# A change to a kernel

A Trainium2 kernel in raw Bass. Each change is traced through the code before it is run; then its result is given, and at the end why.

## The inputs

From the reference program:

~~~python
D_MODEL = 1024
BATCH = 1
SEQ = 512
DEPTH = 2
CTX_LEN = 256
GRID_W = 64
Q_BLOCK = 128
ROPE_THETA = 10000.0
EPS = 1e-6
HEAD_DIM = 64
N_BRANCH = 4
BRANCH_WIDTH = 4 * HEAD_DIM
MLA_HEADS = 4
MLA_Q_LORA = 192
MLA_KV_LORA = 128
MLA_NOPE = 64
MLA_ROPE = 32
MLA_V = 64
MLA_QK = MLA_NOPE + MLA_ROPE
NA_HEADS = 4
NA_ROWS = 8
NA_COLS = 16
DIFF_HEADS = 4
DIFF_DIM = 32
GQA_HEADS = 4
GQA_KV_HEADS = 2
D_FF = 4 * D_MODEL
SPLIT_SIZES = (MLA_Q_LORA, MLA_KV_LORA, MLA_ROPE,
               3 * NA_HEADS * HEAD_DIM,
               3 * DIFF_HEADS * 2 * DIFF_DIM,
               (GQA_HEADS + 2 * GQA_KV_HEADS) * HEAD_DIM,
               N_BRANCH * D_MODEL)
IN_COLS = sum(SPLIT_SIZES)
kernel_name = 'hybrid_gated_branch_dit_block'
_drawn_inputs = setup_inputs
def setup_inputs(seed: int = 0) -> dict:
    key = jax.random.key(seed)
    k = jax.random.split(key, 31)
    L, D = DEPTH, D_MODEL
    def nrm(i, shape, scale):
        return scale * jax.random.normal(k[i], shape, jnp.float32)
    def gain(i, shape):
        return 1.0 + nrm(i, shape, 0.1)
    return {
        'x': nrm(0, (BATCH, SEQ, D), 1.0),
        'c': nrm(1, (BATCH, D), 1.0),
        'ctx': nrm(2, (BATCH, CTX_LEN, D), 1.0),
        'c_ctx': nrm(3, (D,), 1.0),
        'w_ada': nrm(4, (L, D, 6 * D), 0.5 * D ** -0.5),
        'b_ada': nrm(5, (L, 6 * D), 0.02),
        'g_norm1': gain(6, (L, D)),
        'g_norm2': gain(7, (L, D)),
        'w_in': nrm(8, (L, D, IN_COLS), D ** -0.5),
        'g_mla_qa': gain(9, (L, MLA_Q_LORA)),
        'w_mla_uq': nrm(10, (L, MLA_Q_LORA, MLA_HEADS * MLA_QK), MLA_Q_LORA ** -0.5),
        'g_mla_kva': gain(11, (L, MLA_KV_LORA)),
        'w_mla_ukv': nrm(12, (L, MLA_KV_LORA, MLA_HEADS * (MLA_NOPE + MLA_V)), MLA_KV_LORA ** -0.5),
        'g_mla_q': gain(13, (L, MLA_QK)),
        'g_mla_k': gain(14, (L, MLA_QK)),
        'g_na_q': gain(15, (L, HEAD_DIM)),
        'g_na_k': gain(16, (L, HEAD_DIM)),
        'na_rpb': nrm(17, (L, NA_HEADS, 2 * NA_ROWS - 1, 2 * NA_COLS - 1), 0.02),
        'g_diff_q': gain(18, (L, DIFF_DIM)),
        'g_diff_k': gain(19, (L, DIFF_DIM)),
        'diff_lq1': nrm(20, (L, DIFF_DIM), 0.1),
        'diff_lk1': nrm(21, (L, DIFF_DIM), 0.1),
        'diff_lq2': nrm(22, (L, DIFF_DIM), 0.1),
        'diff_lk2': nrm(23, (L, DIFF_DIM), 0.1),
        'g_diff_sub': gain(24, (L, 2 * DIFF_DIM)),
        'g_gqa_q': gain(25, (L, HEAD_DIM)),
        'g_gqa_k': gain(26, (L, HEAD_DIM)),
        'w_branch': nrm(27, (L, N_BRANCH, BRANCH_WIDTH, D), BRANCH_WIDTH ** -0.5),
        'w_out': nrm(28, (L, D, D), D ** -0.5),
        'w_up': nrm(29, (L, D, D_FF), D ** -0.5),
        'w_down': nrm(30, (L, D_FF, D), D_FF ** -0.5),
    }
def setup_inputs(seed=0):
    import zlib
    import numpy as np
    out = dict(_drawn_inputs(seed))
    spreads = {}
    factors = {'g_norm1': 3.587,
     'g_mla_qa': 8.0,
     'g_mla_kva': 8.0,
     'g_mla_q': 8.0,
     'g_mla_k': 8.0,
     'g_na_q': 8.0,
     'g_na_k': 8.0,
     'na_rpb': 8.0,
     'g_diff_q': 8.0,
     'g_diff_k': 8.0,
     'diff_lq1': 8.0,
     'diff_lk1': 8.0,
     'diff_lq2': 8.0,
     'diff_lk2': 8.0,
     'g_diff_sub': 3.187,
     'g_gqa_q': 8.0,
     'g_gqa_k': 8.0}
    for name, (base, spread) in spreads.items():
        noise = np.random.default_rng([zlib.crc32(name.encode()), seed]).standard_normal(out[name].shape)
        drawn = base * np.exp(spread * noise) if base else spread * noise
        out[name] = __import__('jax').numpy.asarray(drawn.astype(out[name].dtype))
    for name, factor in factors.items():
        out[name] = (out[name] * factor).astype(out[name].dtype)
    return out
~~~

## The kernel

This version passes the check below. Parts that the changes do not touch are left out, as marked.

~~~python
import math
from contextlib import ExitStack
import numpy as np
import concourse.bass as bass
from concourse import mybir
D, DEPTH, S, C = 1024, 2, 512, 256
T = S + C
P = 128
KT = D // P
GW, GR = 64, S // 64
HD, NH = 64, 4
QL, KVL, RD, NOPE, QK = 192, 128, 32, 64, 96
DD = 32
EPS = 1e-6
NEG = -1.0e30
GQA_ORDER = (0, 2, 1, 3)
NT, NTL = T // P, S // P
ZG = 480
NKVG, NQG = 3, 2
ZC = ZG * (NKVG + NQG)
CQ, NAQ, DQ, GQ, CKV, KR, NAK, NAV, DK, DV, GK, GV = np.cumsum(
    [0, 192, 256, 256, 256, 128, 32, 256, 256, 256, 256, 128]).tolist()
MLO = NAK
NZ, NP4, NO, NM = 20, 32, 8, 64
NCH = NZ + NP4 + NO + NM
SLOTS = 4
WMAX = 10 * P
ADA0 = 16
ADAN = 48
# ... lines 30 to 35 left out
SM = _o
def na_tiles(i):
    return list(range(max(i - 1, 0), min(i + 2, NTL)))
NA_KIND = [0, 1, 1, 2]
NA_TAB = [(0, 256), (256, 384), (640, 256)]
NA_SRC = [128, 0, 0]
def program(nc, a, out):
    f32, f32r = mybir.dt.float32, mybir.dt.float32r
    ALU, ACT, AX = mybir.AluOpType, mybir.ActivationFunctionType, mybir.AxisListType
    ctx = ExitStack()
    with ctx:
        sem = lambda name: ctx.enter_context(nc.semaphore(name))
        persistent = lambda name, shape, dt=f32: ctx.enter_context(nc.sbuf_tensor(name, shape, dt))
        x_sb = persistent("x_sb", [P, KT, T])
# ... lines 50 to 54 left out
        rstd = persistent("rstd", [P, T])
# ... lines 56 to 63 left out
        mod = persistent("mod", [P, DEPTH, ADAN, 2])
        nscale = persistent("nscale", [P, DEPTH, 2, KT, 2])
        neglam = persistent("neglam", [P, 1])
        lam_t = persistent("lam_t", [P, 4])
        lam_p = persistent("lam_p", [P, 2, DD])
        ss_m = persistent("ss_m", [P, 60])
        row_mask = persistent("row_mask", [P, 6])
        nmax = persistent("nmax", [P, 8, 2, 2])
        rsum = persistent("rsum", [P, 8, 2, 2])
        rinv = persistent("rinv", [P, 8, 2])
        KB = 1024
        Z_END = NT * ZC * 4
        F1 = Z_END
        Y0 = F1 + 2 * KT * T * 4
        A0 = (nc.sbuf_usable_end - (Y0 + 25 * KB)) // 64 * 64
        assert nc.sbuf_base <= A0
        at = lambda name, off, shape, dt=f32: nc.alloc_sbuf_tensor_at(name, shape, dt, offset=A0 + off)
        z = at("z", 0, [P, NT, ZC])
        act0 = at("act0", 0, [P, 2, KT, T], f32r)
        act1 = at("act1", F1, [P, 2, KT, T], f32r)
        ada_init = at("ada_init", 0, [P, ADA0, KT * P])
        ada_acc0 = at("ada_acc0", Y0 + 6 * KB, [P, 2, KT * P])
        sig = at("sig", 48 * KB, [P, 2, T])
        y_sb = at("y_sb", Y0, [P, KT, T])
        n_a = at("n_a", Y0, [P, 2, T])
        n_b = at("n_b", Y0 + 6 * KB, [P, 2, T])
        r_sb = at("r_sb", Y0, [P, 2, T])
        q_sb = at("q_sb", Y0 + 6 * KB, [P, 2, T])
        tmp_z = [at("tmp_z0", Y0, [P, NT, 256]), at("tmp_z1", Y0 + 6 * KB, [P, NT, 256])]
        ss_z = at("ss_z", Y0 + 12 * KB, [P, 256])
        ukv_sb = at("ukv_sb", Y0 + 13 * KB, [P, 512])
        uq_sb = at("uq_sb", Y0 + 15 * KB, [P, 2, 384])
        rope_sb = at("rope_sb", Y0 + 18 * KB, [P, NTL, 192])
        small = at("small", Y0 + 21 * KB, [P, SM])
        A_ = F1
        cT = at("cT", A_ + 9 * KB, [P, 3, T])
        mlaq = at("mlaq", A_ + 24 * KB, [P, NT, 384])
        mlak = at("mlak", A_ + 33 * KB, [P, NT, 384])
        mlav = at("mlav", A_ + 42 * KB, [P, NT, 256])
        QT = at("QT", A_, [P, 2, T])
        KTr = at("KTr", A_ + 6 * KB, [P, 4, T])
        QTm = at("QTm", A_, [P, 4, T])
        KTm = at("KTm", A_ + 12 * KB, [P, 4, T])
        na_T = at("na_T", A_ + 18 * KB, [P, NH, 384])
        na_tab = ada_w[:, 0, :]
        na_mask = at("na_mask", Y0 + 13 * KB, [P, 896])
        Pp = [at("Pp0", Y0, [P, T]), at("Pp1", Y0 + 3 * KB, [P, T])]
        Pq = [at("Pq0", A_ + 18 * KB, [P, T]), at("Pq1", A_ + 21 * KB, [P, T])]
        PTs = at("PTs", Y0 + 6 * KB, [P, 2, T])
        ps = ctx.enter_context(nc.psum_tensor("ps", [P, 8, 512], f32))
# ... lines 114 to 120 left out
        w_ready = sem("w_ready")
        w_used = sem("w_used")
# ... lines 123 to 133 left out
        std_ready, normed, modded, h_ready = sem("std_ready"), sem("normed"), sem("modded"), sem("h_ready")
# ... lines 135 to 144 left out
        bank_free = sem("bank_free")
# ... lines 146 to 161 left out
        PREP = [("cq", CQ, 1, 192, "qa", True, 0, 0), ("naq", NAQ, 4, 64, "nq", True, 0, 0),
# ... lines 163 to 165 left out
        NB = 2
# ... lines 167 to 177 left out
        BR = ("na", "diff0", "diff1", "gqa", "mla")
        HEADS = {"na": range(NH), "diff0": (0, 1), "diff1": (2, 3), "gqa": range(NH), "mla": range(NH)}
        PIECES = {"up": 3, "na": 4, "diff0": 3, "diff1": 3, "gqa": 4, "mla": 8}
        is_diff = lambda b: b.startswith("diff")
        TILE_ORDER = ((0, 4, 1, 5, 2, 3), (0, 1, 2, 3))
# ... lines 183 to 185 left out
        def unit_base(l, b):
            u = m = 0
            for k in range(DEPTH):
                for c in BR:
                    if (k, c) == (l, b):
                        return u, m
                    u += len(units[k][c])
                    m += len(units[k][c]) * nmaps[c]
        def piece_base(l, b, parity=None):
            count = lambda c: PIECES[c] if parity is None else (PIECES[c] + 1 - parity) // 2
            order = ("up",) + BR
            return (sum(count(c) for c in order) * l + sum(count(c) for c in order[:order.index(b)]))
        def key_tiles(b, t):
            if t >= NTL:
                return list(range(NTL, NT))
            return (na_tiles(t) if b == "na" else list(range(NTL))) + list(range(NTL, NT))
        def branch_view(b):
            return {"na": ((z, NAQ), (z, NAK), (z, NAV)), "diff0": ((z, DQ), (z, DK), (z, DV)),
                    "diff1": ((z, DQ + 128), (z, DK + 128), (z, DV)),
                    "gqa": ((z, GQ), (z, GK), (z, GV)), "mla": ((mlaq, 0), (mlak, 0), (mlav, 0))}[b]
        def up_pieces(l):
            return [(z, col, w, n, [(cT[0:w, i, :], None)]) for i, (col, w, n) in
                    enumerate(((CQ, P, ntq(l)), (CQ + P, 64, ntq(l)), (CKV, P, NT)))]
        def pieces(l, b):
            (qs, q0), (ks, k0), _ = branch_view(b)
            if b == "mla":
                return ([(qs, q0 + 96 * h, 96, ntq(l), [(QTm[0:96, h, :], None)]) for h in range(4)]
                        + [(ks, k0 + 96 * h, 96, NT, [(KTm[0:96, h, :], None)]) for h in range(4)])
            nq = 1 if is_diff(b) else 2
            per, m0 = (4, 2) if is_diff(b) else (2, 0)
            parts = {"na": ((0, (0, 1)), (1, (0, 1))), "gqa": ((0, (0,)), (0, (1,)))}.get(b, ((0, (0, 1)), (0, (2, 3))))
            return ([(qs, q0 + 128 * j, 128, ntq(l), [(QT[:, j, :], None)]) for j in range(nq)]
                    + [(ks, k0 + 128 * j, 128, NT, [(KTr[:, per * j + i, :], row_mask[:, m0 + i:m0 + i + 1])
                                                    for i in kept]) for j, kept in parts])
        def o_dest(b, h, t):
            if b == "gqa":
                h = GQA_ORDER[h]
            c0 = {"na": NAQ, "diff0": DQ, "diff1": DQ, "gqa": GQ, "mla": MLO}[b] + 64 * h
            return z[:, t, c0:c0 + 64]
        def qk_operands(b, h, mp, t):
            q = slice(t * P, t * P + P)
            if b == "mla":
                return QTm[0:96, h, q], KTm[0:96, h, :]
            if is_diff(b):
                return QT[:, 0, q], KTr[:, (h % 2) * 2 + mp, :]
            if b == "na":
                return QT[:, h // 2, q], KTr[:, h, :]
            return QT[:, h // 2, q], KTr[:, h % 2, :]
        def v_slice(b, h, kt):
            (vs, v0) = branch_view(b)[2]
            hv = h % 2 if b == "gqa" else h
            return vs[:, kt, v0 + 64 * hv:v0 + 64 * hv + 64]
        S_BANK = [0, 2]
        PT_BANK, O_BANK = 4, 6
        ZBANKS = 6
        NSTEP = NP4 + NO + NM
# ... lines 242 to 245 left out
        ADA_STEPS = (1, 3, 5, 9, 11, 13)
        LAST_PHASE = 1 + 4 * DEPTH
        n_up = lambda l: up_base(l) + len(up_list(l))
        ROOT_UNIT = (18, 13)
# ... lines 250 to 252 left out
        PH = {"pe": pe_phase, "act": act_phase, "dve": dve_phase}
        def barrier(eng, me):
            eng.drain().then_inc(PH[me], 1)
            phase[me] += 1
            for other in PH:
                if other != me:
                    eng.wait_ge(PH[other], phase[me])
        CH0 = lambda l: l * NCH
        def scale_rows(e, link, src, c0, heads, d, nt, ss, g):
            v = src[:, 0:nt, c0:c0 + heads * d].rearrange("p t (h d) -> p t h d", d=d)
            link(e.tensor_tensor(v, v, ss.unsqueeze(3).to_broadcast([P, nt, heads, d]), ALU.mult))
            o, w = GO[g]
            gb = small[:, o:o + w].unsqueeze(1).unsqueeze(1).to_broadcast([P, nt, heads, d])
            link(e.tensor_tensor(v, v, gb, ALU.mult))
        def rope(e, link, src, c0, heads, stride, d, tab, tmp):
            n, s0 = d // 4, c0 - (stride - d)
            v = src[:, 0:NTL, s0:s0 + heads * stride].rearrange("p t (h s) -> p t h s", s=stride)[:, :, :, stride - d:stride]
            w = tmp.rearrange("p t (h d) -> p t h d", d=d)
            for q in range(4):
                o = q ^ 1
                sin = rope_sb[:, :, tab + d + q * n:tab + d + (q + 1) * n].unsqueeze(2).to_broadcast([P, NTL, heads, n])
                ins = e.tensor_tensor(w[:, :, :, q * n:(q + 1) * n], v[:, :, :, o * n:(o + 1) * n], sin, ALU.mult)
            link(ins)
            cos = rope_sb[:, :, tab:tab + d].unsqueeze(2).to_broadcast([P, NTL, heads, d])
            link(e.tensor_tensor(v, v, cos, ALU.mult))
            link(e.tensor_tensor(v, v, w, ALU.add))
        @block.sync
        def _(sp):
            for dst, src in ((c_sb, a["cT"]), (b_sb, a["b_ada"]), (gn_sb, a["gn"]), (ident, a["ident"])):
                sp.dma_start(dst[:], src).then_inc(const_in, 16)
            for j in (2, 0, 3, 1):
                if j == 1:
                    sp.dma_start(x_sb[:], a["xT"]).then_inc(x_in, 16)
                n = ADA0 // 4
                sp.dma_start(ada_init[:, j * n:(j + 1) * n, :],
                             a["w_ada"][j * n:(j + 1) * n].rearrange("j p n -> p j n")).then_inc(ada_first[j], 16)
            def load(c, src, width, k):
                if not isinstance(c, int) or c >= 2:
                    sp.wait_ge(w_ready, c - 1)
                sp.dma_start(w_raw[:, k, 0:width], src).then_inc(w_in[k], 16)
            for l in range(DEPTH):
# ... lines 294 to 307 left out
            sp.wait_ge(dve_phase, LAST_PHASE)
            sp.dma_start(out, x_sb[:, :, 0:S]).then_inc(out_done, 16)
            sp.wait_ge(out_done, 16)
        @block.gpsimd
        def _(pool):
            chain = [0]
            def link(ins):
                chain[0] += 1
                ins.then_inc(pool_step, 1)
                pool.wait_ge(pool_step, chain[0])
            def sums(src, c0, heads, d, nt, tmp, ss):
                v, w = src[:, 0:nt, c0:c0 + heads * d], tmp[:, 0:nt, 0:heads * d]
                link(nc.gpsimd.tensor_tensor(w, v, v, ALU.mult))
                w = w.rearrange("p t (h d) -> p t h d", d=d)
                ss = ss if len(ss.shape) == 3 else ss.rearrange("p (t h) -> p t h", h=heads)
                n = d
                while n % 2 == 0:
                    n = n // 2
                    link(nc.gpsimd.tensor_tensor(w[:, :, :, 0:n], w[:, :, :, 0:n], w[:, :, :, n:2 * n], ALU.add))
                for i in range(1, n):
                    link(nc.gpsimd.tensor_tensor(w[:, :, :, 0:1], w[:, :, :, 0:1], w[:, :, :, i:i + 1], ALU.add))
                link(nc.gpsimd.tensor_scalar(ss, w[:, :, :, 0], 1.0 / d, EPS, ALU.mult, ALU.add))
            def low(c, width, k):
                pool.wait_ge(w_rounded, c + 1)
                nc.gpsimd.tensor_tensor(w_lo[:, k, 0:width], w_raw[:, k % 2, 0:width],
                                        w_hi[:, k, 0:width].bitcast(f32), ALU.subtract).then_inc(w_ready, 1)
            for l in range(DEPTH):
                c0 = CH0(l)
# ... lines 336 to 374 left out
        def residual(l, part, m, sg, p):
            for i, (t0, tn) in enumerate(sg):
                ins = nc.vector.scalar_tensor_tensor(
                    x_sb[:, m, t0:t0 + tn], ps[:, 3 * p + 2 * i, 0:tn], mod[:, l, part * KT + m, i:i + 1],
                    x_sb[:, m, t0:t0 + tn], ALU.mult, ALU.add)
            ins.then_inc(bank_free, 1)
        @block.scalar
        def _(act):
            chain = [0]
            def link(ins):
                chain[0] += 1
                ins.then_inc(act_step, 1)
                act.wait_ge(act_step, chain[0])
            def high(c, width, k, first=False):
                act.wait_ge(w_in[k % 2], (c // 2) * 16 + 16 if isinstance(c, int) else c * 8 + (16 - 8 * (k % 2)))
                if not first:
                    act.wait_ge(w_used, c - 3)
                nc.scalar.activation(w_hi[:, k, 0:width], w_raw[:, k % 2, 0:width], ACT.Copy).then_inc(w_rounded, 1)
            def square(f, kt, tt):
                if kt >= 3:
                    act.wait_ge(sq_added, stat_base(f)[1] + kt - 2)
                nc.scalar.activation(n_a[:, kt % 2, 0:tt] if kt else rstd[:, 0:tt], x_sb[:, kt, 0:tt],
                                     ACT.Square).then_inc(sq_ready, 1)
            def roots_of_sums(f, sg):
                act.wait_ge(ssq_done, f + 1)
                for i, (t0, tn) in enumerate(sg):
                    nc.scalar.activation(rstd[:, t0:t0 + tn], ps[:, i, 0:tn], ACT.Sqrt, bias=eps_sb[:, 0:1],
                                         scale=1.0 / D).then_inc(std_ready, 1)
            def norm(l, which, dst, sg):
                n = norm_no["act"]
                for kt in range(KT):
                    act.wait_ge(normed, n * KT + kt + 1)
                    if kt >= 2:
                        act.wait_ge(h_ready, n * KT + kt - 1)
                    for v, (t0, tn) in enumerate(sg):
                        ins = nc.scalar.activation(n_a[:, kt % 2, t0:t0 + tn], n_b[:, kt % 2, t0:t0 + tn], ACT.Identity,
                                                   bias=mod[:, l, (3 * which) * KT + kt, v:v + 1],
                                                   scale=nscale[:, l, which, kt, v:v + 1])
                        if v < len(sg) - 1:
                            continue
                        link(ins)
                    tt = sg[-1][0] + sg[-1][1]
                    nc.scalar.activation(dst[:, 0, kt, 0:tt], n_a[:, kt % 2, 0:tt], ACT.Copy).then_inc(modded, 1)
                norm_no["act"] += 1
            act.wait_ge(const_in, 16 * 4)
            nc.scalar.activation(csig[:], c_sb[:], ACT.Sigmoid).then_inc(c_sig, 1)
            act.wait_ge(x_in, 16)
            for kt in range(KT):
                square(0, kt, T)
            roots_of_sums(0, both)
            for c in range(SLOTS):
                high(c, 2 * ZG, c, first=True)
            barrier(act, "act")
            for l in range(DEPTH):
                sg, c0 = segs(l), CH0(l)
                for dst, src in ((small, a["small"][l:l + 1, :].to_broadcast([P, SM])), (rope_sb, a["rope"]),
                                 (uq_sb, a["uq"][l]), (ukv_sb, a["ukv"][l])):
                    act.dma_start(dst[:], src).then_inc(late_in, 16)
                if l:
                    roots_of_sums(2 * l, both)
                norm(l, 0, act1, both)
                def roots(k):
                    act.wait_ge(ss_ready, l * NB + k + 1)
                    for p in (p for p in PREP if p[7] == k):
                        s0 = ss_off[p[0]]
                        s1 = s0 + (ntq(l) if p[5] else NT) * p[2]
                        ins = nc.scalar.activation(ss_z[:, s0:s1], ss_z[:, s0:s1], ACT.Sqrt)
                    ins.then_inc(rt_ready, 1)
                for g in range(5):
                    n = zt(l, g)
                    for tt in range(n):
# ... lines 446 to 453 left out
                        nc.scalar.activation(z[:, tt, g * ZG:(g + 1) * ZG], ps[:, k % ZBANKS, 0:ZG],
                                             ACT.Copy).then_inc(z_copied, 1)
                act.wait_ge(lam_s, l + 1)
                nc.scalar.activation(lam_t[:, 2:4], lam_t[:, 0:2], ACT.Exp).then_inc(lam_e, 1)
                def copy_pieces(todo, base):
                    for i, (src, col, w, n, dsts) in enumerate(todo):
                        if i % 2 == 0:
                            continue
                        act.wait_ge(piece_t, base + i + 1)
                        piece = flat[0:w, S_BANK[1] * 512:S_BANK[1] * 512 + n * P]
                        for dst, keep in dsts:
                            ins = nc.scalar.activation(dst[:, 0:n * P], piece, ACT.Copy,
                                                       scale=1.0 if keep is None else keep)
                        ins.then_inc(piece_a, 1)
# ... lines 468 to 474 left out
                for b in BR:
                    ub, mb = unit_base(l, b)
                    us = units[l][b]
                    def exps(u):
# ... lines 479 to 482 left out
                        for mp in range(nmaps[b]):
# ... lines 484 to 488 left out
                            W = P * len(kts)
                            if b == "na" and t < NTL:
                                L = W - C
# ... lines 492 to 498 left out
                    def pt_copy(u):
                        W = P * len(key_tiles(b, us[u][1]))
                        act.wait_ge(pt_ready, ub + u + 1)
                        if ub + u >= 2:
                            act.wait_ge(o_ready, ub + u - 1)
                        nc.scalar.activation(PTs[:, u % 2, 0:W], flat[:, PT_BANK * 512:PT_BANK * 512 + W],
                                             ACT.Copy).then_inc(pt_copied, 1)
                    exps(0)
                    for u in range(len(us)):
# ... lines 508 to 523 left out
                for i in range(8):
                    act.wait_ge(ot_ready, l * 8 + i + 1)
                    tn = ntq(l) * P
                    src = flat[:, (i % 3) * 1024:(i % 3) * 1024 + tn]
                    nc.scalar.activation(act1[:, 0, i, 0:tn], src, ACT.Copy).then_inc(ot_hi, 1)
                barrier(act, "act")
                norm(l, 0, act0, sg)
# ... lines 531 to 535 left out
                def reload_ada(m, pair):
                    act.wait_ge(ada_summed, m * 2 + (2 + pair + 1))
                    for i in range(2):
                        act.dma_start(ada_w[:, i, :], a["w_ada"][m * 4 + (ADA0 + 2 * (pair + 1) + i)]).then_inc(ada_in[i], 16)
                def gates(m, first):
                    for bb in range(4):
                        act.wait_ge(w_used, m * 4 + (cb + bb + 1))
                        p = bb % 2
                        for i, (t0, tn) in enumerate(sg):
# ... lines 545 to 557 left out
                for kt in range(KT):
                    nc.scalar.activation(act0[:, 0, kt, 0:tt], y_sb[:, kt, 0:tt], ACT.Copy).then_inc(y_hi, 1)
                cb += NP4
                act.wait_ge(y_ready, (l + 1) * KT)
                for j in range(NO):
                    high(cb + j + 4, KT * P, j % SLOTS)
                    act.wait_ge(bank_free, 2 + l * NSTEP + NP4 + j + 1)
                    square(2 * l + 1, j, tt)
                barrier(act, "act")
# ... lines 567 to 569 left out
                def quarter(q, last):
                    for j in range(16):
                        c = q * 16 + (cb + j)
                        act.wait_ge(w_used, c + 1)
                        if j < 8:
                            p = j % 2
# ... lines 576 to 579 left out
                            act.wait_ge(relu_ready, q * 8 + (l * 32 + j + 1))
                            nc.scalar.activation(act0[:, 0, j, 0:tt], r_sb[:, p, 0:tt], ACT.Square).then_inc(a_hi, 1)
                        if not last:
                            high(c + 4, KT * P, j % SLOTS)
# ... lines 584 to 587 left out
                        if last and j >= 8 and l + 1 < DEPTH:
                            act.wait_ge(bank_free, 2 + l * NSTEP + NP4 + NO + 16 * q + j + 1)
                            square(2 * l + 2, j - 8, tt)
                        if ada_on and j - 1 in ADA_STEPS and not (last and j - 1 == ADA_STEPS[-1]):
# ... lines 592 to 600 left out
        def _(dve):
            chain = [0]
            def link(ins):
                chain[0] += 1
                ins.then_inc(dve_step, 1)
                dve.wait_ge(dve_step, chain[0])
            tt_op = nc.vector.tensor_tensor
            def row_products(w, acc, n, count):
                for kt in range(KT):
                    for v in range(2):
                        o = acc[:, v, :].rearrange("p (n c) -> p n c", c=P)
                        wk = w[:, 0:n, kt * P:(kt + 1) * P]
                        if kt == 0:
                            ins = nc.vector.tensor_scalar(o, wk, csilu[:, kt, v:v + 1], None, ALU.mult)
                        else:
                            dve.wait_ge(ada_step, count + (2 * kt + v - 1))
                            ins = nc.vector.scalar_tensor_tensor(o, wk, csilu[:, kt, v:v + 1], o, ALU.mult, ALU.add)
                        ins.then_inc(ada_summed if (kt, v) == (KT - 1, 1) else ada_step, 1)
            def take_mod(l, j0, j1):
                src = ada_ps[:, l * 2 * ADAN + 2 * j0:l * 2 * ADAN + 2 * j1].rearrange("p (j v) -> p j v", v=2)
                link(tt_op(mod[:, l, j0:j1, :], src, b_sb[:, l, j0:j1].unsqueeze(2).to_broadcast([P, j1 - j0, 2]), ALU.add))
            def take_scale(l, which):
                j0 = (3 * which + 1) * KT
                link(nc.vector.tensor_scalar(nscale[:, l, which, :, :], mod[:, l, j0:j0 + KT, :], 1.0, None, ALU.add))
                link(tt_op(nscale[:, l, which, :, :], nscale[:, l, which, :, :],
                           gn_sb[:, l, which, :].unsqueeze(2).to_broadcast([P, KT, 2]), ALU.mult))
            def add_square(f, kt, tt):
                r, a_ = stat_base(f)
                dve.wait_ge(sq_ready, r + kt + 1)
                if kt >= 2:
                    dve.wait_ge(sq_added, a_ + kt - 1)
                tt_op(rstd[:, 0:tt], rstd[:, 0:tt], n_a[:, kt % 2, 0:tt], ALU.add).then_inc(sq_added, 1)
            def inverse_roots(f, tt):
                dve.wait_ge(std_ready, 2 * f + 2 if tt == T else 2 * f + 1)
                link(nc.vector.reciprocal(rstd[:, 0:tt], rstd[:, 0:tt]))
            def norm(l, which, dst, sg):
                n = norm_no["dve"]
                tt = sg[-1][0] + sg[-1][1]
                def times(kt):
                    if kt >= 2:
                        dve.wait_ge(modded, n * KT + kt - 1)
                    tt_op(n_b[:, kt % 2, 0:tt], x_sb[:, kt, 0:tt], rstd[:, 0:tt], ALU.mult).then_inc(normed, 1)
                times(0)
                for kt in range(KT):
                    if kt + 1 < KT:
                        times(kt + 1)
                    dve.wait_ge(modded, n * KT + kt + 1)
                    tt_op(dst[:, 1, kt, 0:tt], n_a[:, kt % 2, 0:tt], dst[:, 0, kt, 0:tt].bitcast(f32),
                          ALU.subtract).then_inc(h_ready, 1)
                norm_no["dve"] += 1
            def sums(src, c0, heads, d, nt, tmp, ss):
                v = src[:, 0:nt, c0:c0 + heads * d]
                w = tmp[:, 0:nt, 0:heads * d]
                link(tt_op(w, v, v, ALU.mult))
                link(nc.vector.tensor_reduce(ss, w.rearrange("p t (h d) -> p t h d", d=d), AX.X, ALU.add))
                return nc.vector.tensor_scalar(ss, ss, 1.0 / d, EPS, ALU.mult, ALU.add)
            def inverse(ss, mul):
                link(nc.vector.reciprocal(ss, ss))
                if mul != 1.0:
                    link(nc.vector.tensor_scalar(ss, ss, mul, None, ALU.mult))
            nc.vector.memset(ones[:], 1.0)
            link(nc.vector.memset(row_mask[:], 0.0))
            for i in range(2):
                nc.vector.memset(row_mask[64 * i:64 * i + 64, i:i + 1], 1.0)
            for i in range(4):
                nc.vector.memset(row_mask[32 * i:32 * i + 32, 2 + i:3 + i], 1.0)
            ins = nc.vector.memset(eps_sb[:], EPS)
            link(ins)
            dve.drain().then_inc(bank_free, 2)
            dve.wait_ge(c_sig, 1)
            dve.wait_ge(const_in, 16 * 4)
            tt_op(csilu[:], c_sb[:], csig[:], ALU.mult).then_inc(c_ready, 1)
            dve.wait_ge(c_ready, 1)
            for j in range(2):
# ... lines 675 to 683 left out
            for l in range(DEPTH):
# ... lines 685 to 690 left out
                def copy_pieces(todo, base, i0, i1):
                    for i in range(i0, min(i1, len(todo)), 2):
                        src, col, w, n, dsts = todo[i]
                        dve.wait_ge(piece_t, base + i + 1)
                        piece = flat[0:w, S_BANK[0] * 512:S_BANK[0] * 512 + n * P]
                        for dst, keep in dsts:
                            if keep is None:
                                ins = nc.vector.tensor_copy(dst[:, 0:n * P], piece)
                            else:
                                ins = nc.vector.tensor_scalar(dst[:, 0:n * P], piece, keep, None, ALU.mult)
                        ins.then_inc(piece_c, 1)
# ... lines 702 to 730 left out
                for i in range(len(up_list(l))):
# ... lines 732 to 734 left out
                    if kind == "q":
                        nc.vector.tensor_copy(mlaq[:, t, :], ps[:, bank, 0:384]).then_inc(up_copied, 1)
                    else:
                        nc.vector.tensor_copy(mlak[:, t, :].rearrange("p (h d) -> p h d", d=QK)[:, :, 0:NOPE],
                                              ps[:, bank, 0:256].rearrange("p (h d) -> p h d", d=NOPE))
                        nc.vector.tensor_copy(mlak[:, t, :].rearrange("p (h d) -> p h d", d=QK)[:, :, NOPE:QK],
                                              z[:, t, KR:KR + RD].unsqueeze(1).to_broadcast([P, NH, RD]))
                        nc.vector.tensor_copy(mlav[:, t, :], ps[:, bank, 256:512]).then_inc(up_copied, 1)
                dve.wait_ge(lam_e, l + 1)
                link(tt_op(neglam[:], lam_t[:, 3:4], lam_t[:, 2:3], ALU.subtract))
# ... lines 745 to 747 left out
                for b in BR:
                    ub, mb = unit_base(l, b)
                    us = units[l][b]
                    def maxima(u):
                        h, t = us[u]
                        kts = key_tiles(b, t)
                        W = P * len(kts)
# ... lines 755 to 759 left out
                        for mp in range(nmaps[b]):
# ... lines 761 to 763 left out
                            if b == "na" and t < NTL:
                                L = W - C
# ... lines 766 to 772 left out
                                nc.vector.scalar_tensor_tensor(nmax[:, e, 0, 0:1], nmax[:, e, 1, 0:1], -1.0,
                                                               nmax[:, e, 1, 1:2], ALU.mult, ALU.min).then_inc(max_ready, 1)
                            else:
                                nc.vector.tensor_reduce(nmax[:, e, mp, 0:1], s[:, 0:W], AX.X, ALU.max,
                                                        negate=True).then_inc(max_ready, 1)
                    def combine(u):
                        e = (ub + u) % 8
                        W = P * len(key_tiles(b, us[u][1]))
                        dve.wait_ge(exp_done, mb + 2 * u + 2)
                        link(nc.vector.reciprocal(rinv[:, e, :], rsum[:, e, :, 0]))
                        link(nc.vector.scalar_tensor_tensor(rinv[:, e, 1:2], rinv[:, e, 1:2], neglam[:, 0:1],
                                                            rsum[:, e, 0, 0:1], ALU.mult, ALU.mult))
                        nc.vector.scalar_tensor_tensor(Pp[u % 2][:, 0:W], Pq[u % 2][:, 0:W], rinv[:, e, 1:2],
                                                       Pp[u % 2][:, 0:W], ALU.mult, ALU.add).then_inc(diff_done, 1)
                    def outputs(u):
                        h, t = us[u]
                        e = (ub + u) % 8
                        if not is_diff(b):
                            dve.wait_ge(exp_done, mb + u + 1)
                            if b == "na" and t < NTL:
                                link(tt_op(rsum[:, e, 0, 0:1], rsum[:, e, 0, 0:1], rsum[:, e, 0, 1:2], ALU.add))
                            link(nc.vector.reciprocal(rinv[:, e, 0:1], rsum[:, e, 0, 0:1]))
                        dve.wait_ge(o_ready, ub + u + 1)
                        nc.vector.tensor_scalar(o_dest(b, h, t), ps[:, O_BANK + u % 2, 0:HD],
                                                rinv[:, e, 0:1], None, ALU.mult).then_inc(o_done, 1)
                    nb = BR[BR.index(b) + 1] if b != BR[-1] else None
                    maxima(0)
                    if is_diff(b):
                        combine(0)
                    for u in range(len(us)):
# ... lines 803 to 816 left out
                        if u == ROOT_UNIT[l] + 1 and b == "gqa":
                            dve.wait_ge(sub_roots, l + 1)
                            link(nc.vector.reciprocal(ss_z[:, 0:4 * ntq(l)], ss_z[:, 0:4 * ntq(l)]))
                            nc.vector.tensor_scalar(ss_z[:, 0:4 * ntq(l)], ss_z[:, 0:4 * ntq(l)], 1.0 - lam_init, None,
                                                    ALU.mult).then_inc(sub_inv, 1)
                    if nb:
                        copy_pieces(pieces(l, nb), piece_base(l, nb), 2, PIECES[nb])
                    outputs(len(us) - 1)
                for i in range(8):
                    dve.wait_ge(ot_hi, l * 8 + i + 1)
                    tn = ntq(l) * P
                    src = flat[:, (i % 3) * 1024:(i % 3) * 1024 + tn]
                    tt_op(act1[:, 1, i, 0:tn], src, act1[:, 0, i, 0:tn].bitcast(f32), ALU.subtract).then_inc(ot_lo, 1)
                barrier(dve, "dve")
                norm(l, 0, act0, sg)
                fb = 2 + l * NSTEP
                tt = sg[-1][0] + sg[-1][1]
                def gate(m, first):
                    for bb in range(4):
                        p = bb % 2
                        dve.wait_ge(sig_ready, m * 4 + (l * NP4 + bb + 1))
                        for i, (t0, tn) in enumerate(sg):
                            src = ps[:, 3 * p + 1, 0:tn] if i == 0 else ps[:, 3 * p + 2, C:2 * C]
                            dst = y_sb[:, m, t0:t0 + tn] if bb == 0 else sig[:, p, t0:t0 + tn]
                            ins = tt_op(dst, sig[:, p, t0:t0 + tn], src, ALU.mult)
                        if bb:
                            ins.then_inc(gated, 1)
                            dve.wait_ge(gated, m * 3 + (l * 24 + bb))
                            ins = tt_op(y_sb[:, m, 0:tt], y_sb[:, m, 0:tt], sig[:, p, 0:tt], ALU.add)
                        ins.then_inc(bank_free, 1)
                        dve.wait_ge(bank_free, m * 4 + (fb + bb + 1))
                        if l == 0 and bb in ((1, 2) if first else (0, 2)):
                            for i in range(2):
                                dve.wait_ge(ada_in[i], m * 32 + 16 * (bb // 2 + 1))
                            dve.wait_ge(ada_used, m * 2 + bb // 2)
                            row_products(ada_w, ada_acc, 2, m * 30 + (30 + 15 * (bb // 2)))
# ... lines 853 to 911 left out
        def _(pe):
            mm, tr = nc.tensor.matmul, nc.tensor.transpose
            def sum_squares(f, sg):
                pe.wait_ge(sq_ready, stat_base(f + 1)[0])
                pe.wait_ge(sq_added, stat_base(f + 1)[1])
                for i, (t0, tn) in enumerate(sg):
                    ins = mm(ps[:, i, 0:tn], ones[:], rstd[:, t0:t0 + tn], start=True, stop=True)
                ins.then_inc(ssq_done, 1)
            def chunk_products(outs, slot, kts, act_t, act_kt, sg, before=None):
                for i, kt in enumerate(kts):
                    if before:
                        before(i)
                    for n, (w, h) in enumerate(((w_hi, 0), (w_hi, 1), (w_lo, 0))):
                        for o, (t0, tn) in zip(outs, sg):
                            ins = mm(o[:, 0:tn], w[:, slot, kt * P:kt * P + P], act_t[:, h, act_kt + i, t0:t0 + tn],
                                     start=i == 0 and n == 0, stop=i == len(kts) - 1 and n == 2)
                return ins
            def column_sums(acc, n, col):
                for i in range(n):
                    for v in range(2):
                        ins = mm(col(2 * i + v), acc[:, v, i * P:(i + 1) * P], ones[:, 0:1], start=True, stop=True)
                return ins
# ... lines 934 to 946 left out
            for l in range(DEPTH):
# ... lines 948 to 951 left out
                for g in range(5):
                    n = zt(l, g)
                    step = n if g == 0 else 2
                    for tt in range(0, n, step):
# ... lines 956 to 958 left out
                        for kt in range(KT):
                            if tt == 0 and kt % 2 == 0:
                                pe.wait_ge(w_ready, c0 + 4 * g + kt // 2 + 1)
                            if g == 0 and tt == 0:
                                pe.wait_ge(h_ready, h_base(l) + kt + 1)
                            slot, w0 = (4 * g + kt // 2) % SLOTS, (kt % 2) * ZG
                            for ti in tiles:
# ... lines 966 to 971 left out
                            if tt == n - step and kt % 2 == 1:
                                if kt < KT - 1:
                                    ins.then_inc(w_used, 1)
                                else:
                                    pe.drain().then_inc(w_used, 1)
                def transpose_piece(i, piece, base, maps):
                    src, col, w, n, _ = piece
# ... lines 979 to 989 left out
                def bases(b):
                    return piece_base(l, b, 0), piece_base(l, b, 1)
                def wait_pieces(b):
                    pe.wait_ge(piece_c, bases(b)[0] + (PIECES[b] + 1) // 2)
                    pe.wait_ge(piece_a, bases(b)[1] + PIECES[b] // 2)
# ... lines 995 to 1012 left out
                for b in BR:
# ... lines 1014 to 1033 left out
                    def transposes(u):
                        if is_diff(b):
                            pe.wait_ge(diff_done, diff_base(l, b) + u + 1)
                        else:
                            pe.wait_ge(exp_done, mb + u + 1)
                        if ub + u >= 1:
                            pe.wait_ge(pt_copied, ub + u)
                        for j in range(len(key_tiles(b, us[u][1]))):
                            c_ = PT_BANK * 512 + j * P
                            ins = tr(flat[:, c_:c_ + P], Pp[u % 2][:, j * P:j * P + P], ident[:])
                        ins.then_inc(pt_ready, 1)
                    def values(u):
                        h, t = us[u]
                        kts = key_tiles(b, t)
                        pe.wait_ge(pt_copied, ub + u + 1)
                        if ub + u >= 2:
                            pe.wait_ge(o_done, ub + u - 1)
                        for j, kt in enumerate(kts):
                            ins = mm(ps[:, O_BANK + u % 2, 0:HD], PTs[:, u % 2, j * P:j * P + P],
                                     v_slice(b, h, kt), start=j == 0, stop=j == len(kts) - 1)
                        ins.then_inc(o_ready, 1)
# ... lines 1055 to 1070 left out
                    values(len(us) - 1)
                pe.wait_ge(o_done, unit_base(l, BR[-1])[0] + len(units[l][BR[-1]]))
                pe.wait_ge(sub_prepared, l + 1)
                for i in range(8):
# ... lines 1075 to 1077 left out
                    for t in range(ntq(l)):
                        c_ = (i % 3) * 1024 + t * P
                        ins = tr(flat[:, c_:c_ + P], z[:, t, c_in:c_in + P], ident[:])
                    ins.then_inc(ot_ready, 1)
                barrier(pe, "pe")
                cb, fb = c0 + NZ, 2 + l * NSTEP
                def two_chunks(c, f, slot, h, which, width):
                    pe.wait_ge(w_ready, c + 2)
                    pe.wait_ge(bank_free, f)
                    for kt in range(KT):
                        pe.wait_ge(h_ready, h_base(l) + which * KT + kt + 1)
                        for p in range(2):
                            for n, (w, half) in enumerate(((w_hi, 0), (w_hi, 1), (w_lo, 0))):
                                for o, (t0, tn) in zip((ps[:, 3 * p, :], ps[:, 3 * p + 2, 0:width]), sg):
                                    ins = mm(o[:, 0:tn], w[:, slot + p, kt * P:kt * P + P], h[:, half, kt, t0:t0 + tn],
                                             start=kt == 0 and n == 0, stop=kt == KT - 1 and n == 2)
                    return ins
                def gated_branches(m, first):
                    for bb in range(4):
                        p = bb % 2
                        if first and bb == 0:
                            two_chunks(cb, fb, 0, act0, 1, C)
                        elif not (first and bb == 1):
                            pe.wait_ge(w_ready, m * 4 + (cb + bb + 1))
                            pe.wait_ge(bank_free, m * 4 + (fb + bb - 1))
                            chunk_products([ps[:, 3 * p, :], ps[:, 3 * p + 2, 0:C]], bb, range(8), act0, 0, sg)
                        chunk_products([ps[:, 3 * p + 1, :], ps[:, 3 * p + 2, C:2 * C]], bb, range(8, 10), act1, 2 * bb,
                                       sg).then_inc(w_used, 1)
                        if l == 0 and bb == 0 and not first:
                            pair_columns(m, -1)
                        if l == 0 and bb == 2:
                            pair_columns(m, 0)
                def pair_columns(m, pair):
                    pe.wait_ge(ada_summed, m * 2 + (2 + pair + 1))
                    column_sums(ada_acc, 2, lambda i: ada_ps[:, bass.ds(m * 8 + (2 * ADA0 + 4 * pair + i), 1)]
                                ).then_inc(ada_used, 1)
                gated_branches(0, True)
                with pe.Fori(1, KT) as m:
                    gated_branches(m, False)
                if l == 0:
                    pair_columns(KT, -1)
                barrier(pe, "pe")
                cb, fb = cb + NP4, fb + NP4
                for j in range(NO):
                    p = j % 2
                    pe.wait_ge(w_ready, cb + j + 1)
                    pe.wait_ge(bank_free, fb + j - 1)
                    def y_rows(kt):
                        pe.wait_ge(y_ready, l * KT + kt + 1)
                    chunk_products([ps[:, 3 * p, :], ps[:, 3 * p + 2, :]], j % SLOTS, range(8), act0, 0, sg,
                                   y_rows if j == 0 else None).then_inc(w_used, 1)
                barrier(pe, "pe")
                sum_squares(2 * l + 1, sg)
                cb, fb = cb + NO, fb + NO
                def quarter(q, first):
                    for j in range(16):
                        p = j % 2
                        def a_rows(kt):
                            pe.wait_ge(a_ready, q * 8 + (l * 32 + kt + 1))
                        if first and j == 0:
                            two_chunks(cb, fb, 0, act1, 2, C).then_inc(w_used, 2)
                        elif not (first and j == 1):
                            pe.wait_ge(w_ready, q * 16 + (cb + j + 1))
                            pe.wait_ge(bank_free, q * 16 + (fb + j - 1))
                            chunk_products([ps[:, 3 * p, :], ps[:, 3 * p + 2, :]], j % SLOTS, range(8),
                                           act1 if j < 8 else act0, 0, sg, a_rows if j == 8 else None).then_inc(w_used, 1)
                        if l == 0 and j - 2 in ADA_STEPS:
                            n = ADA_STEPS.index(j - 2)
# ... lines 1146 to 1152 left out
def kernel(x, c, ctx, c_ctx, w_ada, b_ada, g_norm1, g_norm2, w_in, g_mla_qa, w_mla_uq, g_mla_kva, w_mla_ukv,
# ... lines 1154 to 1157 left out
    L = DEPTH
# ... lines 1159 to 1166 left out
    def tiles(w, cols):
        l, k, n = w.shape
        return w.reshape(l, k // P, P, n // cols, cols).transpose(0, 3, 2, 1, 4).reshape(l, n // cols, P, -1)
# ... lines 1170 to 1217 left out
    aps = {k: nc.dram_tensor("in_" + k, v.shape, mybir.dt.from_np(v.dtype), kind="ExternalInput").ap() for k, v in arrays.items()}
    out = nc.dram_tensor("out", (P, KT, S), mybir.dt.float32, kind="ExternalOutput").ap()
    program(nc, aps, out)
    ins = {"in_" + k: v for k, v in arrays.items()}
# ... lines 1222 to 1226 left out
~~~

## The check

Each version is built for the chip and then run in the instruction-level simulator with its race detector on. The run must end, and the outputs must be finite and agree with the reference within bounds. A version can fail by a data race, a semaphore race, a deadlock, NaN or inf, wrong values, a read of memory that it has not written, or a refusal by the build. The simulator fills memory that was never written with NaN and refuses most reads of bytes that still belong to an earlier tile.

## Change 1, to the kernel above

~~~diff
--- before.py
+++ after.py
@@ -86,7 +86,7 @@
         sig = at("sig", 48 * KB, [P, 2, T])
         y_sb = at("y_sb", Y0, [P, KT, T])
         n_a = at("n_a", Y0, [P, 2, T])
-        n_b = at("n_b", Y0 + 6 * KB, [P, 2, T])
+        n_b = at("n_b", Y0, [P, 4, T])
         r_sb = at("r_sb", Y0, [P, 2, T])
         q_sb = at("q_sb", Y0 + 6 * KB, [P, 2, T])
         tmp_z = [at("tmp_z0", Y0, [P, NT, 256]), at("tmp_z1", Y0 + 6 * KB, [P, NT, 256])]
@@ -404,17 +404,10 @@
                 n = norm_no["act"]
                 for kt in range(KT):
                     act.wait_ge(normed, n * KT + kt + 1)
-                    if kt >= 2:
-                        act.wait_ge(h_ready, n * KT + kt - 1)
                     for v, (t0, tn) in enumerate(sg):
-                        ins = nc.scalar.activation(n_a[:, kt % 2, t0:t0 + tn], n_b[:, kt % 2, t0:t0 + tn], ACT.Identity,
-                                                   bias=mod[:, l, (3 * which) * KT + kt, v:v + 1],
-                                                   scale=nscale[:, l, which, kt, v:v + 1])
-                        if v < len(sg) - 1:
-                            continue
-                        link(ins)
-                    tt = sg[-1][0] + sg[-1][1]
-                    nc.scalar.activation(dst[:, 0, kt, 0:tt], n_a[:, kt % 2, 0:tt], ACT.Copy).then_inc(modded, 1)
+                        ins = nc.scalar.activation(dst[:, 0, kt, t0:t0 + tn], n_b[:, kt % 4, t0:t0 + tn], ACT.Identity,
+                                                   bias=mod[:, l, (3 * which) * KT + kt, v:v + 1])
+                    ins.then_inc(modded, 1)
                 norm_no["act"] += 1
             act.wait_ge(const_in, 16 * 4)
             nc.scalar.activation(csig[:], c_sb[:], ACT.Sigmoid).then_inc(c_sig, 1)
@@ -637,16 +630,23 @@
                 n = norm_no["dve"]
                 tt = sg[-1][0] + sg[-1][1]
                 def times(kt):
-                    if kt >= 2:
-                        dve.wait_ge(modded, n * KT + kt - 1)
-                    tt_op(n_b[:, kt % 2, 0:tt], x_sb[:, kt, 0:tt], rstd[:, 0:tt], ALU.mult).then_inc(normed, 1)
+                    if kt >= 4:
+                        dve.wait_ge(h_ready, n * KT + kt - 3)
+                    for v, (t0, tn) in enumerate(sg):
+                        ins = nc.vector.scalar_tensor_tensor(
+                            n_b[:, kt % 4, t0:t0 + tn], x_sb[:, kt, t0:t0 + tn], nscale[:, l, which, kt, v:v + 1],
+                            rstd[:, t0:t0 + tn], ALU.mult, ALU.mult)
+                    ins.then_inc(normed, 1)
                 times(0)
                 for kt in range(KT):
                     if kt + 1 < KT:
                         times(kt + 1)
                     dve.wait_ge(modded, n * KT + kt + 1)
-                    tt_op(dst[:, 1, kt, 0:tt], n_a[:, kt % 2, 0:tt], dst[:, 0, kt, 0:tt].bitcast(f32),
-                          ALU.subtract).then_inc(h_ready, 1)
+                    for v, (t0, tn) in enumerate(sg):
+                        ins = nc.vector.scalar_tensor_tensor(
+                            dst[:, 1, kt, t0:t0 + tn], n_b[:, kt % 4, t0:t0 + tn], mod[:, l, (3 * which) * KT + kt, v:v + 1],
+                            dst[:, 0, kt, t0:t0 + tn].bitcast(f32), ALU.add, ALU.subtract)
+                    ins.then_inc(h_ready, 1)
                 norm_no["dve"] += 1
             def sums(src, c0, heads, d, nt, tmp, ss):
                 v = src[:, 0:nt, c0:c0 + heads * d]
@@ -1096,13 +1096,18 @@
                     for bb in range(4):
                         p = bb % 2
                         if first and bb == 0:
-                            two_chunks(cb, fb, 0, act0, 1, C)
+                            pe.wait_ge(w_ready, cb + 2)
+                            pe.wait_ge(bank_free, fb)
+                            for b2 in range(2):
+                                chunk_products([ps[:, 3 * b2 + 1, :], ps[:, 3 * b2 + 2, C:2 * C]], b2, range(8, 10),
+                                               act1, 2 * b2, sg)
+                            two_chunks(cb, fb, 0, act0, 1, C).then_inc(w_used, 2)
                         elif not (first and bb == 1):
                             pe.wait_ge(w_ready, m * 4 + (cb + bb + 1))
                             pe.wait_ge(bank_free, m * 4 + (fb + bb - 1))
                             chunk_products([ps[:, 3 * p, :], ps[:, 3 * p + 2, 0:C]], bb, range(8), act0, 0, sg)
-                        chunk_products([ps[:, 3 * p + 1, :], ps[:, 3 * p + 2, C:2 * C]], bb, range(8, 10), act1, 2 * bb,
-                                       sg).then_inc(w_used, 1)
+                            chunk_products([ps[:, 3 * p + 1, :], ps[:, 3 * p + 2, C:2 * C]], bb, range(8, 10), act1, 2 * bb,
+                                           sg).then_inc(w_used, 1)
                         if l == 0 and bb == 0 and not first:
                             pair_columns(m, -1)
                         if l == 0 and bb == 2:
~~~

### Trace

1. The hunks.
- Hunk 1: `n_b` moves from `Y0 + 6 KB`, `[P, 2, T]`, to `Y0`, `[P, 4, T]`. It now overlaps `n_a`.
- Hunk 2 (ACT `norm`): one Identity per segment writes `dst[:, 0, kt]` (f32r) from `n_b[:, kt % 4]`. The `h_ready` wait, `link`, `scale` and the `n_a` stage go. `modded` rides on the last segment.
- Hunk 3 (DVE `norm`): `times` writes `n_b[:, kt % 4]` as `x * nscale * rstd` and waits on `h_ready` instead of `modded`. The low half becomes `(n_b + mod) - hi`.
- Hunk 4 (PE `gated_branches`): for m = 0 the `act1` products of bb 0 and 1 (banks 1, 2, 4, 5) move ahead of `two_chunks`, which increments `w_used` by 2.

2. Space. T = 768, so a slot is 3072 bytes. Four slots span Y0 to Y0 + 12 KB, the bytes of old `n_a` (0 to 6 KB) plus old `n_b` (6 to 12 KB). `ss_z` starts at 12 KB and is untouched. New slots 0 and 1 are `n_a` slots 0 and 1.

3. Arithmetic. Old: `nscale * (x * rstd) + mod`. New: `n_b = (x * nscale) * rstd`, hi = round(`n_b + mod`), lo = (`n_b + mod`) − hi. Both engines compute in fp32, so the sum differs by rounding only. `nscale` and `mod` are fp32 SBUF pointer scalars starting at partition 0, and both tensor inputs start at partition 0.

4. Slot reuse, n = 0.
- `times(0)` and `times(1)` write slots 0 and 1; `normed` reaches 1, then 2.
- ACT kt = 0 waits `normed >= 1`. DVE low kt = 0 waits `modded >= 1`.
- `times(4)` is issued in trip kt = 3, overwrites slot 0 and waits `h_ready >= 1`. That is low kt = 0, itself behind ACT's read through `modded >= 1`.
- `times(7)` waits `h_ready >= 4`, which is low kt = 3, the last reader of slot 3.

Does the DVE read its own `n_b` write too early? The chain `times` → `normed` → ACT → `modded` → low orders it. For the first segment, which carries no increment, the Trainium skill's page "PSUM — Partial Sum Buffer" gives the ScalarE and VectorE queues as strict FIFO. Each of the three semaphores still counts 8 per norm, and every wait points to the same kt, in the order of that chain, or, in `times(kt)`, to low kt − 4, which the DVE stream issues ahead of it, so no cycle forms.

5. `nscale` now has a DVE reader. Its writer `take_scale` ends in `link(...)` on the DVE, which is a completion wait. The call sites are left out. The old ACT `norm` has no wait for `nscale` other than `normed`, so within the printed lines the write precedes `times(0)` in the DVE stream. `take_mod` is linked the same way.

6. Aliasing with `n_a`. Who last touched `n_a` before `times(0)` writes slot 0? `square` writes `n_a[:, kt % 2]` and `add_square` reads it.
- PE `sum_squares` waits for all of `sq_ready` and `sq_added`, then increments `ssq_done`.
- ACT `roots_of_sums` waits on it and increments `std_ready`.
- DVE `inverse_roots` waits on that and links, and `times` needs that `rstd`.

So the squares are finished for the first and third norm of a layer. The second norm follows `barrier(dve, "dve")`, which also covers `Pp` at Y0. By then the Pool engine has raised `sub_prepared`, which the PE waits on before its barrier.

7. After the second norm, `y_sb` (Y0 to 24 KB) is written by `gate`. `tt_op(dst, sig..., src)` with `dst = y_sb[:, 0]` covers slot 0. It waits `sig_ready`, which comes from ACT `gates` after `w_used >= cb + 1`. That increment now sits on the last matmul of `two_chunks`, which waited `h_ready` for kt = 7. All reads of `n_b` therefore precede the write.

After the first norm, `tmp_z0` at Y0 is written once z exists, and z needs PE products that wait `h_ready` up to kt = 7. After the third norm, `r_sb` at Y0 follows `w_used`, raised by `two_chunks(..., act1, 2, C)` behind the same waits. Part of those lines is left out.

8. The removed ACT wait on `h_ready` guarded only the reuse of `n_a`, and `link` guarded the `n_a` read by the Copy; both accesses are gone. The write to `dst[:, 0, kt]` now comes right after `normed`, one ACT instruction earlier than before, with no lost cross-engine edge for `dst`.

9. Hunk 4, PSUM bits. The order for p = 0 is now: bank 1 and bank 2 columns 256 to 512 (group Y, start then 5 more matmuls each), then `two_chunks` into bank 0 and bank 2 columns 0 to 256 (group G).

Does G's `start` destroy Y? The same PSUM page says a first matmul clears the written-bits of the whole bank but not the data, and uncovered bytes stay readable. Y is complete before G starts: b2 = 0 and b2 = 1 both finish before `two_chunks`. Nothing accumulates into columns 256 to 512 afterwards until bb = 2 starts afresh. Inside `two_chunks`, banks 0, 2, 3 and 5 each hold one open group. `gate` reads `ps[:, 3 * p + 2, C:2 * C]` and gets Y intact. For l = 1 only `sg[0]` appears to exist, so banks 2 and 5 drop out of the zip.

10. Inputs of the moved products. `act1[:, h, 0..3]` holds the transposed outputs, written by ACT (`ot_hi`) and DVE (`ot_lo`) before their barriers, and `barrier(pe, "pe")` precedes `gated_branches`. The norm writes `act0` and Y0, not `act1` (F1 to Y0). Weight slots 0 and 1, columns 8·128 to 10·128 = `WMAX`, need chunks cb and cb + 1: `pe.wait_ge(w_ready, cb + 2)` covers both. Banks 1, 2, 4, 5 were last read before the barrier, and `bank_free >= fb` is kept.

11. `w_used`. Before: +1 after bb 0, +1 after bb 1. Now: +2 at once, then +1 for bb 2 and bb 3, still 4 per m. ACT waits for cb + 1 and cb + 2 are both met by the one increment, when both bank sets are complete. The Trainium skill's page "TensorE: Matmul & The Clock Gate" states matmuls complete in program order, so one increment on the last suffices. Is a jump over cb + 1 ambiguous? One instruction of one engine meets it, so no two increments compete. Slot refills `high(c)` at `w_used >= c - 3` come after all reads of slots 0 and 1. The middle of `gates` is left out.

12. bb = 2 waits `bank_free >= fb + 1`, the DVE's release of bb 0, before rewriting banks 0 to 2. The `pair_columns` calls keep their indentation and positions.

13. Weighing. No count, cycle or accumulation fault was found. The riskiest new access is `times(0)` writing over `n_a` at Y0, closed by `dve.wait_ge(std_ready, ...)` behind `pe.wait_ge(sq_added, ...)`, and by the barrier for the second norm. Next is Y sharing bank 2 with G's later start, closed by program order. The residual risk is a race in unprinted users of Y0. The version is expected to pass.

Verdict before the run: it passes the check (chance of passing: 85 in 100).

### Result

The version passed the check.

## Why change 1 passed

A near version failed with a data race:

~~~text
RaceCondition: Single-core race (core 0)
WRITE(n_b_57) without proper synchronization with prior op READ(n_b_57) which is DVE instruction #58, but this WRITE is only synchronized with DVE instructions through #55.
Prior Instruction I-4085 : DVE TensorScalarPtr wait:S[modded]>=1 out=[dt.float32r@act1_51_set+6144:[[12288, 128], [1, 512]]] in=[dt.float32@n_b_57_set:[[1536, 128], [1, 512]], dt.float32@mod_set:[[192, 128], [1, 1]], dt.float32@act1_51_set:[[12288, 128], [1, 512]]] op0=AluOpType.add reverse0=False op1=AluOpType.subtract reverse1=False apply_transpose=False is_tensor_scalar_addr=False is_scalar_tensor_tensor=True is_tensor_tensor_scan=False negate_second_output=False 
[cut]
~~~

From that version to this one:

~~~diff
--- before.py
+++ after.py
@@ -87,5 +87,5 @@
         y_sb = at("y_sb", Y0, [P, KT, T])
         n_a = at("n_a", Y0, [P, 2, T])
-        n_b = at("n_b", Y0 + 6 * KB, [P, 2, T])
+        n_b = at("n_b", Y0, [P, 4, T])
         r_sb = at("r_sb", Y0, [P, 2, T])
         q_sb = at("q_sb", Y0 + 6 * KB, [P, 2, T])
@@ -406,5 +406,5 @@
                     act.wait_ge(normed, n * KT + kt + 1)
                     for v, (t0, tn) in enumerate(sg):
-                        ins = nc.scalar.activation(dst[:, 0, kt, t0:t0 + tn], n_b[:, kt % 2, t0:t0 + tn], ACT.Identity,
+                        ins = nc.scalar.activation(dst[:, 0, kt, t0:t0 + tn], n_b[:, kt % 4, t0:t0 + tn], ACT.Identity,
                                                    bias=mod[:, l, (3 * which) * KT + kt, v:v + 1])
                     ins.then_inc(modded, 1)
@@ -631,7 +631,9 @@
                 tt = sg[-1][0] + sg[-1][1]
                 def times(kt):
+                    if kt >= 4:
+                        dve.wait_ge(h_ready, n * KT + kt - 3)
                     for v, (t0, tn) in enumerate(sg):
                         ins = nc.vector.scalar_tensor_tensor(
-                            n_b[:, kt % 2, t0:t0 + tn], x_sb[:, kt, t0:t0 + tn], nscale[:, l, which, kt, v:v + 1],
+                            n_b[:, kt % 4, t0:t0 + tn], x_sb[:, kt, t0:t0 + tn], nscale[:, l, which, kt, v:v + 1],
                             rstd[:, t0:t0 + tn], ALU.mult, ALU.mult)
                     ins.then_inc(normed, 1)
@@ -643,5 +645,5 @@
                     for v, (t0, tn) in enumerate(sg):
                         ins = nc.vector.scalar_tensor_tensor(
-                            dst[:, 1, kt, t0:t0 + tn], n_b[:, kt % 2, t0:t0 + tn], mod[:, l, (3 * which) * KT + kt, v:v + 1],
+                            dst[:, 1, kt, t0:t0 + tn], n_b[:, kt % 4, t0:t0 + tn], mod[:, l, (3 * which) * KT + kt, v:v + 1],
                             dst[:, 0, kt, t0:t0 + tn].bitcast(f32), ALU.add, ALU.subtract)
                     ins.then_inc(h_ready, 1)
~~~

The exposed place is the reuse of an `n_b` slot on the DVE. After the change the low-half instruction reads `n_b`, and a later `times` overwrites the same slot on the same engine.

The near version had two slots and no wait in `times`. There `times(2)`, issued at the top of trip kt = 1, writes slot 0 directly after the two low instructions of kt = 0. The message's prior read, I-4085, is that low instruction: it waits `modded>=1`, applies add then subtract, and covers 512 columns. The write is likely the first segment of `times(2)`; the message is cut before naming it. The rule comes from the message: here on the DVE, a write must be synchronized with an earlier read of the same engine, and this one was covered only through #55 while the read was #58.

This version uses `kt % 4` and `dve.wait_ge(h_ready, n * KT + kt - 3)`. With n = 0, `times(4)` waits for `h_ready >= 1`, the completion of low kt = 0, and `times(7)` waits for 4. The original kernel's `n_b` was read only by ACT, guarded by the removed `modded` wait. The Trainium skill's page "VectorE: DVE Perf Modes" measures same-engine read-after-write as unsafe; it does not say so for write-after-read. A chip run: not run.

The trace in hindsight. Step 4 decided it: it tied `times(4)` to `h_ready >= 1` and `times(7)` to `h_ready >= 4`; the near version had two slots and no wait in `times`. Steps 5, 6, 7 and 11 rested partly on left-out lines: the `take_scale` call sites, what Pool does before `sub_prepared`, the users of Y0 after each norm, and the middle of `gates`. Step 9 guessed `sg` for l = 1. The pass settles, in the simulator only, the overlap with `n_a` at Y0, the shared banks 2 and 5, and the `w_used` jump by 2.

To carry over. When a change moves the last reader of a rotating buffer onto the engine that also writes it, check that a wait or an explicit drain ahead of the overwrite shows that reader complete, with a wait's value counted from the slot depth; the race detector did not accept program order on the DVE here.
